# A change to a kernel

A Trainium2 kernel in raw Bass. Each change is traced through the code before it is run; then its result is given, and at the end why.

## The inputs

From the reference program:

~~~python
D_MODEL = 1024
BATCH = 1
SEQ = 256
DEPTH = 2
CTX_LEN = 256
GRID_W = 64
FOURIER_WIDTH = D_MODEL // 4
FOURIER_GROUPS = 4
FOURIER_GROUP_DIM = FOURIER_WIDTH // FOURIER_GROUPS
POOL_WINDOWS = (2, 4, 8, 16)
POOL_WIDTH = D_MODEL // 4
POOL_GROUP_DIM = POOL_WIDTH // len(POOL_WINDOWS)
HEAD_DIM = 64
Q_WIDTH = D_MODEL // 2
N_HEADS = Q_WIDTH // HEAD_DIM
N_KV_HEADS = N_HEADS // 4
GQA_GROUP = N_HEADS // N_KV_HEADS
KV_WIDTH = N_KV_HEADS * HEAD_DIM
ROPE_THETA = 10000.0
ROPE_AX_FREQS = HEAD_DIM // 4
Q_BLOCK = 128
N_BRANCHES = 3
OFF_P = FOURIER_WIDTH
OFF_Q = OFF_P + POOL_WIDTH
OFF_K = OFF_Q + Q_WIDTH
OFF_V = OFF_K + KV_WIDTH
OFF_G = OFF_V + KV_WIDTH
IN_COLS = OFF_G + N_BRANCHES * D_MODEL
PEER_HEADS = 8
PEER_KEYS = 128
PEER_EXPERTS = PEER_KEYS * PEER_KEYS
PEER_TOPK = 16
PEER_KEY_DIM = 128
PEER_QDIM = 2 * PEER_KEY_DIM
PEER_CHUNK = 128
EPS = 1e-6
MIX_WIDTH = 2 * D_MODEL
BLOCK = 128
SWA_HEADS = (MIX_WIDTH // 4) // HEAD_DIM
SWA_WINDOW = 128
def setup_inputs(seed=0):
    out = dict(first_inputs(seed))
    for name, value in second_inputs(seed + 1).items():
        if name != "x":
            out[name + "_2"] = value
    return out
def setup_inputs(seed=0):
    import zlib
    import numpy as np
    out = dict(_drawn_inputs(seed))
    spreads = {}
    factors = {'ctx': 2.732,
     'norm_mix': 4.743,
     'pool_scale': 6.209,
     'q_norm': 8.0,
     'k_norm': 8.0,
     'norm_ffn': 3.415,
     'swa_sinks_2': 8.0,
     'ssm_norm_w_2': 3.658,
     'norm_xq_w_2': 8.0,
     'norm_mem_w_2': 8.0}
    for name, (base, spread) in spreads.items():
        noise = np.random.default_rng([zlib.crc32(name.encode()), seed]).standard_normal(out[name].shape)
        drawn = base * np.exp(spread * noise) if base else spread * noise
        out[name] = jnp.asarray(drawn.astype(out[name].dtype))
    for name, factor in factors.items():
        out[name] = (out[name] * factor).astype(out[name].dtype)
    return out
~~~

## The kernel

This version passes the check below. Parts that the changes do not touch are left out, as marked.

~~~python
from contextlib import ExitStack
from itertools import islice
import numpy as np
import concourse.bass as bass
from concourse import mybir
from concourse.alu_op_type import AluOpType as ALU
ACT = mybir.ActivationFunctionType
F32 = mybir.dt.float32
U32 = mybir.dt.uint32
I32 = mybir.dt.int32
AX = mybir.AxisListType.X
P = 128
DM = 1024
# ... lines 14 to 20 left out
SLOT = 4096
TOPK = 16
PEER_HEADS = 8
PICKS = PEER_HEADS * TOPK
# ... lines 25 to 48 left out
    def at(self, n):
        if self.watch:
            self.watch(n)
        return self.sem, self.base + n
    def now(self):
        return self.sem, self.total
# ... lines 55 to 78 left out
    row = (tok // 64).astype(np.float32)[:, None] * inv
# ... lines 80 to 90 left out
def build_kernel(nc, io, out):
# ... lines 92 to 95 left out
    stream = area("stream", 4 * DM).rearrange("p (t d) -> p t d", t=4)
# ... lines 97 to 100 left out
    mixed_v = mixed.rearrange("p (t d) -> p t d", t=4)
# ... lines 102 to 107 left out
    lent = area("lent", SLOT)
# ... lines 109 to 112 left out
    stats = area("stats", 64)
# ... lines 114 to 117 left out
    psum = nc.alloc_psum_tensor("psum", [P, 8, 512], F32)
    ident, ones, iota16 = common[:, 0:128], common[:, 128:256], common[:, 256:272]
# ... lines 120 to 122 left out
    read_v, read_a = signal("read_v"), signal("read_a")
    step_v, step_a = signal("step_v"), signal("step_a")
    ready_v, ready_a, ready_g = signal("ready_v"), signal("ready_a"), signal("ready_g")
# ... lines 126 to 139 left out
    kept = signal("kept")
# ... lines 141 to 150 left out
    plan = []
    guest_loads = set()
# ... lines 153 to 158 left out
    def merge_jobs(part):
        jobs = [(cb, br) for cb in range(2) for br in range(3)]
# ... lines 161 to 167 left out
    def plan_block(key, w, c0, c1):
        plan.append((key, (c1 - c0), [(0, P, w[:, c0:c1].rearrange("(k p) n -> p k n", p=P))]))
# ... lines 170 to 175 left out
    def plan_merge(l, part):
        for cb, br, gates, branches in merge_jobs(part):
            c0 = 512 * cb
            if gates:
                g0 = OFF_G + br * DM + c0
                plan_block(("gate", l, cb, br), io["w_in"][l], g0, g0 + 512)
            if branches and br < 2:
                plan_block(("branch", l, cb, br), io["fourier_w" if br == 0 else "pool_proj"][l], c0, c0 + 512)
            elif branches:
                w = io["attn_proj"][l]
                plan.append((("branch", l, cb, br), 512,
                             [(64 * h, 64, w[256 * h:256 * h + 256, c0:c0 + 512].rearrange("(c d) n -> d c n", d=64))
                              for h in range(2)]))
    def plan_out(l):
        for b in range(2):
            plan_block(("w_out", l, b), io["w_out"][l], 512 * b, 512 * b + 512)
        plan.append((("keys", l), 128, [(0, P, io["peer_keys"][l].rearrange("h s n k -> n (h s) k"))]))
        for b in range(4):
            plan_block(("wq", l, b), io["peer_wq"][l], 512 * b, 512 * b + 512)
    def plan_second(l):
        w = io["w_in_2"][l]
        ahead = W2_AHEAD if l == 0 else []
        for b in ahead:
            guest_loads.add(len(plan))
            plan_block(("w_in2", l, b), w, 512 * b, min(512 * b + 512, W2_TOKEN_COLS))
        for b in range(3):
            plan_block(("conv", l, b), w, W2_TOKEN_COLS + 512 * b, W2_TOKEN_COLS + 512 * b + 512)
        w_k = w.rearrange("(k p) n -> p k n", p=P)
        c0, n = 512 * W2_END, W2_TOKEN_COLS - 512 * W2_END
        plan.append((("end_dt", l), n + DT_COLS, [(0, P, w_k[:, :, c0:c0 + n], 0), (0, P, w_k[:, :, W2_COLS - DT_COLS:W2_COLS], n)]))
        for b in [b for b in W2_FIRST + W2_REST + W2_LAST if b not in ahead]:
            plan_block(("w_in2", l, b), w, 512 * b, min(512 * b + 512, W2_TOKEN_COLS))
        for half in range(2):
            for b in range(2):
                plan_block(("w_out2", l, b, half), io["w_out_2"][l][1024 * half:1024 * half + 1024, :],
                           512 * b, 512 * b + 512)
        plan_memory(l, ("w_mq_2", "w_mo_2"))
    def plan_memory(l, names):
        for name in names:
            for b in range(2):
                plan_block((name, l, b), io[name][l], 512 * b, 512 * b + 512)
    plan_ada()
    for _ in range(2):
        plan_w_in(0)
        if not guest_loads:
            plan_merge(0, "early")
            plan_merge(0, "late")
        else:
            n0 = len(plan)
# ... lines 225 to 228 left out
        if not guest_loads:
            first_guest = len(plan)
            guest_loads.add(first_guest)
    plan_w_in(1)
    n0 = len(plan)
# ... lines 234 to 242 stand in the diff
    for l in range(DEPTH):
        plan_memory(l, ("w_mk_2", "w_mv_2"))
    guest_loads.update(range(first_guest, len(plan)))
    after_gathers.append((len(plan), 3))
    plan_second(0)
# ... lines 248 to 250 left out
    slot_of = []
    last_user = []
    turn = 0
    in_slot = [None] * (RING + 2)
    for n_load, (_, _, load_parts) in enumerate(plan):
        if n_load in beside_ring:
# ... lines 257 to 263 stand in the diff
        last_user.append(in_slot[slot])
        in_slot[slot] = n_load
        arrived = landed[slot] if n_load else first_landed
        arrived.one(16 * len(load_parts))
        landing.append(arrived.now())
# ... lines 269 to 276 left out
    def slot_view(n):
        key, cols, parts = plan[n]
        k = parts[0][2].shape[1]
        place = beside_ring[n][1] if n in beside_ring else lent if slot_of[n] == 2 else ring[:, slot_of[n] * SLOT:(slot_of[n] + 1) * SLOT]
        return place[:, 0:k * cols].rearrange("p (k n) -> p k n", k=k)
    def issue_loads(sp, small=iter(()), each=4):
        while issued[0] < len(plan):
# ... lines 284 to 298 left out
            for p0, np_, src, *at in plan[n][2]:
# ... lines 300 to 304 left out
    def take(pe, key):
        n = len(used)
        assert plan[n][0] == key, (plan[n][0], key)
# ... lines 308 to 312 left out
    host = [None]
# ... lines 314 to 416 left out
    def setup_stage():
# ... lines 418 to 431 left out
        def sync(sp):
            sp.dma_start(common, io["common"]).then_inc(*packs_loaded.one(16))
# ... lines 434 to 459 left out
        with nc.Block() as block:
# ... lines 461 to 465 left out
            def _(pe):
                pe.wait_ge(*packs_loaded.now())
                for a, rows in enumerate(heights):
                    pe.transpose(psum[:, a, 0:rows], row_packs[0:rows, a, :], ident[0:rows, 0:rows]).then_inc(*products.one())
# ... lines 470 to 488 left out
    def load_inputs(sp):
        for t in range(2):
            sp.dma_start(stream[:, t, :], io["x"][0, t * P:t * P + P, :]).then_inc(*loaded.one(16))
            sp.dma_start(stream[:, 2 + t, :], io["ctx"][0, t * P:t * P + P, :]).then_inc(*loaded.one(16))
    small_queue = []
    def small_loads(sp):
        yield sp.dma_start(tables[:, 0:3584], io["first"]).then_inc(*small_loaded.one(16))
        for l in range(DEPTH):
            for g in range(4):
                c0 = (2 * l + g // 2) * P + 64 * (g % 2)
                yield sp.dma_start(pool_blocks[64 * (g % 2):64 * (g % 2) + 64, c0:c0 + 64],
                                   io["pool_w"][l, g]).then_inc(*small_loaded.one(16))
        for l in range(DEPTH):
            for j, name in enumerate(("q_norm", "k_norm")):
                yield sp.dma_start(head_gain[:, (2 * l + j) * HD:(2 * l + j + 1) * HD],
                                   io[name][l:l + 1, :].broadcast_to([P, HD])).then_inc(*small_loaded.one(16))
        r = 0
        for name in ("swa_sinks_2", "b_forget_2", "dt_bias_2", "a_log_2", "d_skip_2"):
            w = io[name].shape[1]
            for l in range(DEPTH):
                yield sp.dma_start(small_rows[:, r:r + w], io[name][l:l + 1, :].broadcast_to([P, w])).then_inc(*small_loaded.one(16))
# ... lines 510 to 517 left out
        for _ in islice(small_queue[0], 6):
            pass
    def rest_of_small(sp):
        for _ in small_queue[0]:
# ... lines 522 to 532 left out
    gains = [norm_cols[:, 16 * i:16 * i + 16].rearrange("p (k s) -> p k s", s=2) for i in range(2)]
# ... lines 534 to 543 left out
    def ada_stage(sync=None):
        open_stage()
        rows = soft[0:2, 0:512]
# ... lines 547 to 569 left out
        def turn(pe, b):
            pe.wait_ge(*ready_a.at(b + 1))
# ... lines 572 to 575 left out
        def tensor(pe):
            for b in range(ADA_FIRST):
                w = take(pe, ("ada", 0, b))
                if b >= 2:
                    pe.wait_ge(*ready_a.at(b - 1))
# ... lines 581 to 589 left out
        def vector(dve):
# ... lines 591 to 605 left out
            for k in range(KD):
                x = turned_s[0][:, k, :]
                dve.tensor_scalar(x, x, first_gain(0, k, 0), first_shift(0, k, 0), ALU.mult, ALU.add).then_inc(*step_v.one())
        def scalar(act):
            for b in range(ADA_FIRST):
# ... lines 611 to 613 left out
                act.copy(rows, psum[0:2, b % 2, :]).then_inc(*ready_a.one())
                if b == 1:
                    act.wait_ge(*loaded.at(64))
                    for t in range(4):
                        act.activation(mixed_v[:, t, :], stream[:, t, :], ACT.Square,
                                       accum_out=stats[:, t:t + 1]).then_inc(*gated.one())
# ... lines 620 to 627 left out
            for k in range(KD):
                x = turned_s[1][:, k, :]
                act.activation(x, x, ACT.Identity, scale=first_gain(0, k, 1), bias=first_shift(0, k, 1)).then_inc(*step_a.one())
# ... lines 631 to 674 left out
        def host(self, stage, pace=None, target=0, limit=None, then_rows=None):
# ... lines 676 to 743 left out
    def gates_of(gate_list, row0=0):
# ... lines 745 to 752 left out
        def vector(dve):
            for i, (w, s, k) in enumerate(gate_list):
                if i >= 3:
                    dve.wait_ge(*products.at(i - 2))
                dve.tensor_scalar(diag[i % 3], ident, mods_v[:, 8 * (2 + 3 * w) + k, s:s + 1], None, ALU.mult).then_inc(*ready_v.one())
# ... lines 758 to 805 left out
    def first_gain(which, k, s):
        return norm_cols[:, 16 * which + 2 * k + s:16 * which + 2 * k + s + 1]
    def first_shift(which, k, s):
        j = (0 if which == 0 else 3) * 8 + k
        return mods[:, 2 * j + s:2 * j + s + 1]
    def inverse_root(dve, dst, sums, scratch, count):
        w = dst.shape[1]
        v, y, t = (scratch[:, w * i:w * i + w] for i in range(3))
        chain(dve, step_v, dve.tensor_scalar(v, sums, 1.0 / count, NORM_EPS, ALU.mult, ALU.add))
        chain(dve, step_v, dve.tensor_scalar(y.bitcast(I32), v.bitcast(I32), 1, None, ALU.logical_shift_right))
        chain(dve, step_v, dve.tensor_scalar(y.bitcast(I32), y.bitcast(I32), -1.0, float(0x5F3759DF), ALU.mult, ALU.add))
        for i in range(3):
            chain(dve, step_v, dve.tensor_tensor(out=t, in0=y, in1=y, op=ALU.mult))
# ... lines 819 to 830 stand in the diff
                act.wait_ge(*products.at(g + 1))
                for q in range(4):
                    k, t = 4 * (g % 2) + q, tiles[g // 2]
                    ins = act.activation(turned_s[t // 2 if place is None else place][:, k, (t % 2) * P:(t % 2) * P + P], psum[:, g % nb, q * P:q * P + P], ACT.Identity,
                                         scale=gain(k, t), bias=shift(k, t) if shift else 0.0)
                ins.then_inc(*read_a.one())
        def vector(dve):
# ... lines 838 to 847 stand in the diff
                if hosted():
                    continue
                dve.wait_ge(*products.at(g + 1))
                for q in range(4):
                    k, t = 4 * (g % 2) + q, tiles[g // 2]
                    ins = dve.tensor_scalar(turned_s[t // 2 if place is None else place][:, k, (t % 2) * P:(t % 2) * P + P], psum[:, g % nb, q * P:q * P + P],
                                            gain(k, t), shift(k, t) if shift else 0.0, ALU.mult, ALU.add)
                ins.then_inc(*read_v.one())
        def tensor(pe):
            for g in range(2 * n):
                t = tiles[g // 2]
                yield g + 1
                pe.wait_ge(*ready_v.at(g // 2 + 1))
                if g >= nb:
# ... lines 862 to 868 stand in the diff
        open_stage()
        nb = banks()
        def tensor(pe):
            for g, (sources, _) in enumerate(groups):
                yield g + 1
                if g >= nb and hosted():
                    pe.wait_ge(*read_a.at(g - nb + 1))
                elif g >= nb:
                    pe.wait_ge(*(read_v if g % 2 == 0 else read_a).at((g - nb) // 2 + 1))
                for q, src in enumerate(sources):
                    mm = pe.transpose(psum[:, g % nb, q * P:q * P + P], src, ident)
                mm.then_inc(*products.one())
        def vector(dve):
            for g in range(0, len(groups), 2):
# ... lines 883 to 886 left out
                for c0, w, dst, scale in groups[g][1]:
                    src = psum[:, g % nb, c0:c0 + w]
# ... lines 889 to 895 left out
        def scalar(act):
            for g in range(len(groups)) if hosted() else range(1, len(groups), 2):
                yield g + 1
                act.wait_ge(*products.at(g + 1))
                for c0, w, dst, scale in groups[g][1]:
                    src = psum[:, g % nb, c0:c0 + w]
# ... lines 902 to 906 left out
    class RawTurn:
        def __init__(self, gain, home, tiles=(0, 1)):
            self.gain, self.home, self.tiles = gain, home, tiles
            self.groups = [(half, t) for half in range(2) for t in tiles]
            self.count = len(self.groups)
        def tensor(self, pe):
            for i, (half, t) in enumerate(self.groups):
                for q in range(4):
                    k = 4 * half + q
                    mm = pe.transpose(psum[:, i, q * P:q * P + P], stream[:, t, k * P:k * P + P], ident)
# ... lines 917 to 925 left out
        def vector(self, dve):
            for i, (half, t) in enumerate(self.groups[:-1]):
                dve.wait_ge(*products.at(i + 1))
                for q in range(4):
                    k = 4 * half + q
                    ins = dve.tensor_scalar(self.home[:, k, t * P:t * P + P], psum[:, i, q * P:q * P + P],
                                            self.gain(k, t), None, ALU.mult)
                ins.then_inc(*read_v.one())
            dve.wait_ge(*ready_a.at(2))
        def scalar(self, act):
# ... lines 936 to 939 left out
            for q in range(4):
                k = 4 * half + q
                ins = act.activation(self.home[:, k, t * P:t * P + P], psum[:, i, q * P:q * P + P], ACT.Copy, scale=self.gain(k, t))
# ... lines 943 to 945 left out
        def squares(self, act):
            for t in range(2):
                act.activation(mixed_v[:, t, :], stream[:, t, :], ACT.Square,
                               accum_out=stats[:, t:t + 1]).then_inc(*ready_a.one())
    roots = stats[:, 60:62]
    roots_row = mixed[:, 2048:2304]
    roots_diag = mixed[:, 2304:2560].rearrange("p (t n) -> p t n", t=2)
    def roots_ahead(copies=()):
        def vector(dve):
            inverse_root(dve, roots, stats[:, 0:2], stats[:, 32:38], DM)
            for t in range(2):
                dve.tensor_scalar(roots_diag[:, t, :], ident, roots[:, t:t + 1], None, ALU.mult).then_inc(*ready_v.one())
# ... lines 958 to 961 left out
            for dst, src, t in copies:
                act.activation(dst, src, ACT.Copy, scale=roots[:, t:t + 1])
        def tensor(pe):
            pe.wait_ge(*ready_v.at(2))
            for t in range(2):
# ... lines 967 to 973 stand in the diff
        for job in jobs:
            keys, kind, items, lhs, dst = job
            for it in items:
                adding = isinstance(dst, tuple)
                groups.append((job, it, "v" if adding or kind == "scaled" or (len(groups) % 2 == 0 and not beside and not hosted()) else "a"))
        order = {"v": turn.count - 1 if turn else 0, "a": 1 if turn else 0}
        nth = []
        for _, _, e in groups:
            order[e] += 1
            nth.append(order[e])
        last = len(groups) - len(jobs[-1][2])
        def after(g):
            return g + 1 if beside and g >= last else g
        def product(g):
            return products.at((turn.count if turn else 0) + after(g) + 1)
        def tensor(pe):
            g = 0
            if turn:
                turn.tensor(pe)
            for job in jobs:
                keys, kind, items, lhs, dst = job
                if beside and job is jobs[-1]:
                    n = len(items)
                    pe.wait_ge(*read_a.at(nth[g + n - 7]))
                    beside[2](pe, ((g + n) % 8, (g + n + 1) % 8))
                weights = []
                for j, key in enumerate(keys):
                    n = len(used) + j
                    assert plan[n][0] == key, (plan[n][0], key)
# ... lines 1003 to 1005 left out
                for j, w in enumerate(weights):
                    pe.wait_ge(*landing[len(used)])
                    for q, it in enumerate(items):
                        b = g + q
                        yield b + 1
                        if ahead and len(ahead) > 2 and b == 3:
                            ahead[2](pe)
                        if ahead and len(ahead) > 2 and b == 7:
                            pe.wait_ge(*emptied.at(1))
                        if j == 0 and b >= nb:
                            pe.wait_ge(*(read_v if groups[b - nb][2] == "v" else read_a).at(nth[b - nb]))
                        for kk in range(w.shape[1]):
                            k, cols = k0 + kk, w.shape[2]
                            if turn and b == 0 and k % 4 == 0:
                                turn.await_half(pe, k // 4)
                            if kind == "rows":
                                mm = pe.matmul(psum[:, b % nb, 0:cols], lhs(k, it), w[:, kk, :],
                                               start=k == 0, stop=k == k_total - 1)
                            else:
                                rhs = lhs(k, None)
                                mm = pe.matmul(psum[:, b % nb, 0:rhs.shape[1]], w[:, kk, it * P:it * P + P], rhs,
                                               start=k == 0, stop=k == k_total - 1)
                        if j == len(weights) - 1:
                            mm.then_inc(*products.one())
# ... lines 1030 to 1036 stand in the diff
        def vector(dve):
            if beside:
                beside[0](dve, (len(groups) % 8, (len(groups) + 1) % 8), last)
                return
            if turn:
                turn.vector(dve)
            if ahead:
                ahead[0](dve)
            for g, (job, it, e) in enumerate(groups):
# ... lines 1046 to 1051 left out
                if isinstance(dst, tuple):
                    how, gate, c0 = dst
                    x = stream[:, it, c0:c0 + 512]
                    if how == "scaled":
                        dve.scalar_tensor_tensor(out=x, in0=psum[:, g % nb, :], scalar=gate(it), in1=x,
                                                 op0=ALU.mult, op1=ALU.add).then_inc(*read_v.one())
                    elif gate is None:
                        dve.tensor_tensor(out=x, in0=psum[:, g % nb, :], in1=x, op=ALU.add).then_inc(*read_v.one())
                    else:
                        tmp = heads[:, 2048 + 512 * (g % 4):2560 + 512 * (g % 4)]
                        dve.tensor_tensor(out=tmp, in0=psum[:, g % nb, :], in1=gate(it)[:, c0:c0 + 512],
# ... lines 1063 to 1065 left out
                else:
# ... lines 1067 to 1070 left out
                    if job[1] == "scaled":
                        dve.scalar_tensor_tensor(out=d, in0=psum[:, g % nb, 0:256], scalar=scale, in1=roots_row,
                                                 op0=ALU.mult, op1=ALU.mult).then_inc(*read_v.one())
                        continue
                    dve.tensor_scalar(d, psum[:, g % nb, 0:d.shape[1]], scale, None, ALU.mult).then_inc(*read_v.one())
        def scalar(act):
            others = beside[1](act) if beside else iter(())
            if turn:
                turn.scalar(act)
            if ahead:
                ahead[1](act)
            for g, (job, it, e) in enumerate(groups):
                if e != "a":
                    continue
                for _ in range(2):
                    next(others, None)
# ... lines 1087 to 1092 left out
                act.activation(d, psum[:, g % nb, 0:d.shape[1]], ACT.Copy, scale=scale).then_inc(*read_a.one())
            for _ in others:
                pass
        run_stage(tensor, vector, scalar, sync)
    def normed(k, t):
        return turned_s[t // 2][:, k, (t % 2) * P:(t % 2) * P + P]
    proj1 = proj[:, 0:2 * 1280].rearrange("p (t n) -> p t n", t=2)
    context_kv = proj[:, 2560:3072].rearrange("p (t n) -> p t n", t=2)
    sims_area = proj[:, 3072:7168]
    row_slots = ([lent[:, DM * u:DM * u + DM] for u in range(4)]
                 + [turned[:, DM * u:DM * u + DM] for u in range(2)]
                 + [proj[:, 7168 + DM * u:8192 + DM * u] for u in range(2)] + [heads[:, DM:2 * DM]])
# ... lines 1105 to 1111 left out
    def branch_stage(l, s):
# ... lines 1113 to 1153 left out
            for u, ch in enumerate(units):
                yield 2 * len(units) + 2 * u + 2
                act.wait_ge(*products.at(2 * len(units) + 2 * u + 2))
                act.activation(pool_t[s][:, ch, :], psum[:, 2 * u + 1, 0:256], ACT.Copy,
                               scale=column("pool_scale", 2 * l + ch)).then_inc(*read_a.one())
# ... lines 1159 to 1164 stand in the diff
    def rotate_work(l, tiles, base, cos, sin, axes, gains):
        f = HD // (2 * axes)
        work = ([sims_area[:, 1536 + 640 * i:2176 + 640 * i] for i in range(2)] if gains else
                [heads[:, 2048 + 640 * i:2688 + 640 * i] for i in range(2)])
        def paired(v):
            return v.rearrange("p (c h d) -> p h c d", h=2, d=HD)
        def halves(v):
            return v.rearrange("p (h c d) -> p h c d", h=2, d=HD)
        def vector(dve):
# ... lines 1174 to 1180 stand in the diff
                if gains:
                    a = work[0].rearrange("p (h d) -> p h d", d=HD)[:, h0:10, :]
                    chain(dve, step_v, dve.tensor_tensor(out=a, in0=xh, in1=xh, op=ALU.mult))
                    chain(dve, step_v, dve.tensor_reduce(stats[:, h0:10], a, AX, ALU.add))
                    inverse_root(dve, stats[:, 10 + h0:20], stats[:, h0:10], stats[:, 24:24 + 3 * n], HD)
                    chain(dve, step_v, dve.tensor_tensor(
                        out=xh, in0=xh, in1=stats[:, 10 + h0:20].unsqueeze(2).broadcast_to([P, n, HD]), op=ALU.mult))
# ... lines 1188 to 1216 left out
    def attention_stage(units, temps, wide, filler=(), sync=None):
# ... lines 1218 to 1263 left out
        def tensor(pe):
            filling, done = fill(pe), 0
            for i in range(n + 3):
                if i < n:
                    u = units[i]
                    yield nth_product(i, 0)
                    if i >= deep:
                        pe.wait_ge(*ready_a.at(i - deep + 1))
# ... lines 1272 to 1303 left out
        def vector(dve):
            for i in range(n + 4):
                if i < n:
# ... lines 1307 to 1313 left out
                    if u.get("mask") is not None:
                        dst = s_buf[i % 2][:, 0:keys]
                        if i >= 2:
                            dve.wait_ge(*ready_a.at(i - 1))
                        if u.get("shift") is not None:
                            chain(dve, step_v, dve.scalar_tensor_tensor(out=dst, in0=src, scalar=u["shift"], in1=u["mask"],
                                                                        op0=ALU.add, op1=ALU.add))
# ... lines 1321 to 1329 left out
                if 1 <= i <= n:
# ... lines 1331 to 1333 left out
                    dve.wait_ge(*ready_a.at(j + 1))
# ... lines 1335 to 1346 left out
                        ins = dve.tensor_copy(mk["dst"], product(j, mk))
                    ins.then_inc(*read_v.one())
        def scalar(act):
            emptying, done = empty(act), 0
            for i in range(n + 4 if hosted() else n + 2):
# ... lines 1352 to 1354 left out
                if i < n:
# ... lines 1356 to 1365 left out
                    act.activation(p_buf[i % 3][:, 0:keys], src, ACT.Exp, bias=neg, accum_out=total).then_inc(*ready_a.one())
# ... lines 1367 to 1387 left out
    def merge_stage(l, s, part="all", place=None, beside=None):
        open_stage()
        deep = banks() // 2
        tiles = [2 * s, 2 * s + 1]
        jobs = merge_jobs(part)
        place = s if place is None else place
# ... lines 1394 to 1441 left out
        def vector(dve):
            others = beside(dve) if beside else iter(())
            for q, ((cb, br, gates, branches), t) in enumerate(units):
# ... lines 1445 to 1453 left out
                kept = attention_gate[:, t % 2, 512 * cb:512 * cb + 512]
                if gates:
                    dve.wait_ge(*read_a.at(q + 1))
                if not branches:
                    dve.tensor_scalar(kept, tanh[q % 2], 1.0, None, ALU.add).then_inc(*read_v.one())
# ... lines 1459 to 1462 left out
                branch = psum[:, 2 * (q % deep) + 1, :]
# ... lines 1464 to 1688 left out
    def softmax_work(t):
        def vector(dve):
# ... lines 1691 to 1695 left out
            dve.wait_ge(*ready_a.at(1))
# ... lines 1697 to 1701 left out
        def scalar(act):
            yield None
            act.wait_ge(*ready_v.at(1))
            act.activation(probs_g[:, t, :], top, ACT.Exp).then_inc(*ready_a.one())
        return vector, scalar
    def topk_stage(l, t, beside=None):
        marked = 9 if beside else 0
        tensor, others = beside(l) if beside else (None, None)
# ... lines 1710 to 1768 left out
    class RowWork:
# ... lines 1770 to 1780 left out
        def place(self, row):
# ... lines 1782 to 1805 left out
        def host(self, stage, row_us, limit=4 * PICKS, parted=False):
            self.row_us, self.limit, self.owed, self.parted = row_us, limit, 0.0, parted
            stage()
        def keep(self, dve, t):
            dve.tensor_copy(kept_row, mixed_v[:, t, :]).then_inc(*kept.one())
            dve.wait_ge(*kept.now())
# ... lines 1812 to 1844 left out
        def scalar_rows(self, act, stop):
            while self.row_act < stop:
# ... lines 1847 to 1861 left out
                act.activation(diags[n % DIAGS], ident, ACT.Copy, scale=dots[:, j:j + 1]).then_inc(diag_ready.sem, 1)
# ... lines 1863 to 1901 left out
    tile_done = {}
# ... lines 1903 to 1907 left out
    def rows_beside_keys(pool, wq0, rows):
        pool.wait_ge(*picked_first.now())
        pool.wait_ge(*used[wq0])
        for row in range(rows):
            issue_row(pool, rows_used.total + row, 0, 0, row)
        begun[0] = rows
    def rows_beside_picks(pool, sums, keys_done, rows):
        pool.wait_ge(*keys_done)
        for row in range(begun[0], rows):
            issue_row(pool, rows_used.total + row, 0, 0, row)
        pool.wait_ge(sums.added.sem, sums.adds(sums.count))
        for row in range(rows, rows + 3):
            issue_row(pool, rows_used.total + row, 0, 0, row)
        begun[0] = rows + 3
    def experts_stage(s, gelu_row, guests, sync=None, follows=None):
        first, picked0 = rows_used.total, 2 * gather_count[0]
        gather_count[0] += 1
        def gather(pool, row, tile0, first, picked0, early):
            r, back = first + row, row_before[first + row]
            t, which, j = tile0 + row // (2 * PICKS), row // PICKS % 2, row % PICKS
            if which == 0 and j == (2 * TOPK if row < PICKS and early else 0):
# ... lines 1929 to 1935 left out
            if row < MORE_ROWS and slot_no[r] == ROWS - 1:
                pool.wait_ge(kept.sem, picked0 + 1)
            issue_row(pool, r, t, which, j)
        ahead = begun[0]
        def gpsimd(pool):
            for row in range(ahead, 4 * PICKS):
# ... lines 1942 to 1962 left out
            @block.sync
            def _(sp):
                issue_loads(sp)
                if stored.total:
                    sp.wait_ge(*stored.now())
# ... lines 1968 to 1979 stand in the diff
            groups.append(([src[:, 512:640]], [(0, 128, k_t[:, j * P:j * P + P], 1.0)]))
        turn_stage(groups)
    def first_attention(s, sync=None):
        q_t, k_t = heads[:, 2048:3072].rearrange("p (c t) -> p c t", c=4), heads[:, 3072:3584]
        tiles = (2 * s, 2 * s + 1)
        key_tiles = [0, 1, 2, 3] if s == 0 else [2, 3]
        def values(k, half):
            if k < 2:
                return proj1[:, k, 1152 + 64 * half:1216 + 64 * half]
            return context_kv[:, k - 2, 128 + 64 * half:192 + 64 * half]
        units = []
        for t in tiles:
            for half in range(2):
                for c in range(4):
                    rows = slice(64 * half, 64 * half + 64)
                    span = slice((t % 2) * P, (t % 2) * P + P)
                    units.append(dict(
                        keys=P * len(key_tiles), scores=[(q_t[rows, c, span], k_t[rows, 0:P * len(key_tiles)])],
                        outputs=[dict(values=lambda k, half=half: values(k, half), p0=64 * half, np=64, c0=0, w=128,
                                      turned=True, dst=attn_t[s][rows, c, span])]))
        wide = P * len(key_tiles)
        attention_stage(units, sims_area[:, 0:7 * wide], wide, sync=sync)
    cos1 = tables[:, 3328:3456].rearrange("p (t d) -> p t d", t=2)
    sin1 = tables[:, 3456:3584].rearrange("p (t d) -> p t d", t=2)
    def attention_base(s):
        def base(t):
            if s == 0 and t >= 2:
# ... lines 2007 to 2014 stand in the diff
            return normed(k, t) if place is None else turned_s[place][:, k, (t % 2) * P:(t % 2) * P + P]
        def store(t, b):
            if s == 0 and t >= 2:
                return context_kv[:, t - 2, :]
            return proj1[:, t % 2, 512 * b:min(512 * b + 512, 1280)]
        linear_stage([([("w_in", l, b)], "rows", tiles + [2, 3] if b == 2 and with_context else tiles, lhs,
                       lambda t, b=b: store(t, b)) for b in range(3)], sync=sync)
    def mix_latents(l, sync):
        tiles = [0, 1, 2, 3]
        return [lambda: project(l, 0, True, None, sync), lambda: branch_stage(l, 0),
                lambda: merge_stage(l, 0, "early", beside=rotate_work(l, tiles, attention_base(0), cos1, sin1, 2, True)),
                lambda: turn_heads(0, tiles), lambda: first_attention(0), lambda: merge_stage(l, 0, "late")]
    def mix_context_first(l):
        return [lambda: project(l, 1, False, None), lambda: branch_stage(l, 1), lambda: merge_stage(l, 1, "first")]
    def mix_context_last(l):
        tiles = [2, 3]
        return [lambda: rotate_stage(l, tiles, attention_base(1), cos1, sin1, 2, True),
                lambda: turn_heads(1, tiles), lambda: first_attention(1), lambda: merge_stage(l, 1, "last")]
    def mix_early(l):
        def last_of_tables():
            branch_stage(l, 0)
            tables_read.append(products.now())
# ... lines 2037 to 2047 stand in the diff
                lambda: linear_stage([([("w_out", l, b)], "rows", tiles, normed, ("add", lambda t: gate_row(0, s), 512 * b))
                                      for b in range(2)], ahead=memory_root() if l == 1 else None),
                lambda: norm_stage(tiles, lambda k, t: first_gain(1, k, s), lambda k, t: first_shift(1, k, s)),
                lambda: turn_back(s), lambda: keys_stage(l, s)]
    def first_block():
# ... lines 2053 to 2056 left out
        project_, branch, merge, turn, attend, merge_late = mix_latents(0, await_small)
        host[0] = sums
        sums.host(project_, 3.0)
        sums.host(branch)
        sums.host(merge, 2.75)
        sums.host(turn)
# ... lines 2063 to 2065 left out
        turn, out_, norm, back, keys = to_keys(0, 0)
        sums.host(turn)
        sums.host(out_, 2.5)
        sums.host(norm)
        sums.host(back)
        wq0 = len(used) + 1
        sums.host(keys, 2.0, then_rows=lambda pool: rows_beside_keys(pool, wq0, 4))
        keys_done = products.now()
        sums.host(lambda: last_picks(0, 0, after=lambda dve: keep_second_modulation(dve, sums)), None, sums.count,
                  then_rows=lambda pool: rows_beside_picks(pool, sums, keys_done, 6))
        host[0] = None
        def beside(stages, row_us, limit=4 * PICKS):
            return [(stage, row_us, limit) for stage in stages]
        wide, slim = (1.2, 0.45), (0.4, 0.4)
        search = lambda l, t: beside([lambda: topk_stage(l, t)], slim, 2 * PICKS)
        experts_stage(0, gate_row(0, 0), [begun[0]] + beside([lambda: probabilities(0), lambda: expert_gates(range(2))] + mix_context_first(0), wide) + [PICKS] + search(0, 1)
                      + beside(mix_context_last(0) + to_keys(0, 1), (1.6, 1.0))
# ... lines 2083 to 2093 stand in the diff
        sums.host(out_, 1.8)
        sums.host(lambda: rest_of_second(sums, 24, 40, 4), None, 32)
        sums.host(norm)
        sums.host(back)
        wq0_ = len(used) + 1
        sums.host(keys, 3.4, then_rows=lambda pool: rows_beside_keys(pool, wq0_, 6))
        keys_done_ = products.now()
        sums.host(lambda: last_picks(1, 0, after=lambda dve: add_rest_of_second(dve, sums, 40, 48, 6)), None, sums.count,
                  then_rows=lambda pool: rows_beside_picks(pool, sums, keys_done_, 9))
        host[0] = None
        experts_stage(0, gate_row(1, 1), [begun[0], (lambda: memory_keys(0), wide, 4 * PICKS, True)]
                      + beside([lambda: probabilities(0), lambda: expert_gates(range(1))], wide)
                      + [(lambda: memory_values(0), wide, 4 * PICKS, True), PICKS]
                      + beside([lambda: topk_stage(1, 1, keys_beside_search)], slim, 2 * PICKS)
                      + [(lambda: memory_values(1), wide, 4 * PICKS, True), (second_ahead, wide, 4 * PICKS, True)])
# ... lines 2109 to 2133 left out
    def load_second(sp):
        sp.dma_start(tables[:, 0:2304], io["second"]).then_inc(*loaded.one(16))
        for t in range(2):
            sp.dma_start(stream[:, 2 + t, :], io["mem_2"][0, t * P:t * P + P, :]).then_inc(*loaded.one(16))
    memory_k = [lifted[:, 0:2048], stream[:, 2:4, :].rearrange("p t d -> p (t d)")]
    memory_v = [lifted[:, 2048:4096], heads[:, 2048:4096]]
    def memory_root():
        def vector(dve):
            dve.wait_ge(*ready_a.at(2))
            inverse_root(dve, stats[:, 18:20], stats[:, 2:4], stats[:, 32:38], DM)
            for t in (2, 3):
                dve.tensor_scalar(mixed_v[:, t, :], stream[:, t, :], stats[:, 16 + t:17 + t], None, ALU.mult).then_inc(*ready_v.one())
        def scalar(act):
            act.wait_ge(*loaded.now())
            for t in (2, 3):
                act.activation(mixed_v[:, t, :], stream[:, t, :], ACT.Square,
                               accum_out=stats[:, t:t + 1]).then_inc(*ready_a.one())
# ... lines 2151 to 2202 left out
    def second_ahead():
# ... lines 2204 to 2230 left out
        def scalar(act):
# ... lines 2232 to 2238 left out
            for j in range(2):
                yield 2 + j
                act.wait_ge(*products.at(j + 1))
                act.copy(mixed_v[:, 3, 512 * j:512 * j + 512], psum[:, 2 + j, :]).then_inc(*read_a.one())
# ... lines 2243 to 2250 left out
        for _ in waiting:
            pass
    def small_work(l):
# ... lines 2254 to 2261 left out
        def vector(dve, banks, products_before):
            def step(ins):
                chain(dve, step_v, ins)
            dve.wait_ge(*ready_a.at(1))
# ... lines 2266 to 2271 left out
            dve.wait_ge(*ready_a.at(2))
# ... lines 2273 to 2310 left out
        def finish(dve, c):
            dve.wait_ge(*ready_a.at(2 + c + 1))
# ... lines 2313 to 2315 left out
        def scalar(act):
            act.activation(a_row, a_log[l], ACT.Exp).then_inc(*ready_a.one())
            act.wait_ge(*ready_v.at(1))
            act.activation(e, e, ACT.Exp).then_inc(*ready_a.one())
            yield
            for c in range(12):
# ... lines 2322 to 2324 left out
                act.activation(tanh[c % 4], conv[:, c, :], ACT.Tanh).then_inc(*ready_a.one())
# ... lines 2326 to 2342 left out
    def second_attention(l):
# ... lines 2344 to 2372 left out
        for t in range(2):
            seen = P * (t + 1)
            for half in range(2):
                for c in range(4):
                    rows = slice(64 * half, 64 * half + 64)
# ... lines 2378 to 2383 left out
        for t in range(2):
            seen = P * (t + 1)
            for h in range(8):
                rows = slice(64 * (h % 2), 64 * (h % 2) + 64)
# ... lines 2388 to 2404 left out
    def ssm_stage(l, y_t):
# ... lines 2406 to 2436 left out
        def tensor(pe):
            others = first_half(pe)
# ... lines 2439 to 2479 left out
        def vector(dve):
# ... lines 2481 to 2488 left out
            for h in range(16):
                dve.wait_ge(*ready_a.at(h + 1))
# ... lines 2491 to 2523 left out
        def scalar(act):
# ... lines 2525 to 2530 left out
            for h in range(16):
# ... lines 2532 to 2545 left out
                act.activation(decay[h % 2], decay[h % 2], ACT.Exp, scale=-1.0).then_inc(*ready_a.one())
        run_stage(tensor, vector, scalar)
    def mean_square():
        squares = turned.rearrange("p (t d) -> p t d", t=2)
        def scalar(act):
            for t in range(2):
                act.activation(squares[:, t, 0:1024], y_v[:, t, 1024:2048], ACT.Square,
                               accum_out=stats[:, t:t + 1]).then_inc(*ready_a.one())
        def vector(dve):
            dve.wait_ge(*ready_a.at(2))
            inverse_root(dve, stats[:, 16:18], stats[:, 0:2], stats[:, 32:38], DM)
        return vector, scalar
    def second_layer(l):
        home = second_home(l)
        turn_mix = RawTurn(lambda k, t: column("norm_mix_w_2", 8 * l + k), home, (0, 1) if l else (1,))
        def token_jobs(blocks, tiles=(0, 1)):
            return [([("w_in2", l, b)], "rows", list(tiles), second_normed(l),
                     lambda t, b=b: (proj2[:, t, 512 * b:min(512 * b + 512, W2_TOKEN_COLS)], roots[:, t:t + 1])) for b in blocks]
        ahead = W2_AHEAD if l == 0 else []
# ... lines 2565 to 2571 left out
        linear_stage(token_jobs([b for b in W2_REST if b not in ahead]), small_work(l))
# ... lines 2573 to 2597 left out
        linear_stage([([("w_mq_2", l, b)], "scaled", [0, 1, 2, 3], lambda k, _: turned_s[0][:, k, :],
                       lambda c, b=b: (q_t[:, 4 * b + c, :], 256 ** -0.5)) for b in range(2)],
                     sync=fetch_memory, ahead=roots_ahead(),
                     turn=RawTurn(lambda k, t: column("norm_xq_w_2", 8 * l + k), turned_s[0]))
# ... lines 2602 to 2612 left out
    def final_stage():
        open_stage()
        gain = lifted[:, 0:DM]
        def sync(sp):
            sp.dma_start(gain, io["final_norm_w_2"].rearrange("(a d) -> a d", a=1).broadcast_to([P, DM]))\
              .then_inc(*loaded.one(16))
            for t in range(2):
                sp.wait_ge(*ready_v.at(t + 1))
                sp.dma_start(out[0, t * P:t * P + P, :], mixed_v[:, t, :]).then_inc(*stored.one(16))
            sp.wait_ge(*stored.now())
        def scalar(act):
            for t in range(2):
                act.activation(mixed_v[:, t, :], stream[:, t, :], ACT.Square,
                               accum_out=stats[:, t:t + 1]).then_inc(*ready_a.one())
        def vector(dve):
            dve.wait_ge(*ready_a.at(2))
            inverse_root(dve, stats[:, 16:18], stats[:, 0:2], stats[:, 32:38], DM)
            dve.wait_ge(*loaded.at(16))
            for t in range(2):
                dve.scalar_tensor_tensor(out=mixed_v[:, t, :], in0=stream[:, t, :], scalar=stats[:, 16 + t:17 + t],
                                         in1=gain, op0=ALU.mult, op1=ALU.mult).then_inc(*ready_v.one())
# ... lines 2634 to 2644 left out
def kernel(**inputs):
# ... lines 2646 to 2650 left out
    arrays, io = {}, {}
    named = {name: inputs[name] for name in _INS}
    named.update(zip(("common", "first", "second"), shape_constants()))
    for name, a in named.items():
        a = _np.ascontiguousarray(a)
        arrays[f"in_{name}_dram"] = a
        io[name] = nc.dram_tensor(f"in_{name}_dram", a.shape, _mybir.dt.from_np(a.dtype), kind="ExternalInput").ap()
# ... lines 2658 to 2662 left out
~~~

## The check

Each version is built for the chip and then run in the instruction-level simulator with its race detector on. The run must end, and the outputs must be finite and agree with the reference within bounds. A version can fail by a data race, a semaphore race, a deadlock, NaN or inf, wrong values, a read of memory that it has not written, or a refusal by the build. The simulator fills memory that was never written with NaN and refuses most reads of bytes that still belong to an earlier tile.

## Change 1, to the kernel above

~~~diff
--- before.py
+++ after.py
@@ -234,9 +234,9 @@
     plan_merge(1, "first")
     branches_beside(n0, 1)
     plan_merge(1, "kept")
+    plan_block(("w_in_kv", 1), io["w_in"][1], 1024, 1280)
     guest_loads.update(range(first_guest, len(plan)))
     after_gathers = [(len(plan), 2)]
-    plan_block(("w_in_kv", 1), io["w_in"][1], 1024, 1280)
     plan_merge(1, "late")
     plan_out(1)
     first_guest = len(plan)
@@ -257,7 +257,7 @@
             slot = beside_ring[n_load][0]
         else:
             skips = plan[n_load][0] == ("conv", 0, 0) or plan[n_load][0][0] == "wq" and plan[n_load][0][2] == 3
-            turn = (turn + (2 if skips and n_load not in guest_loads else 1)) \
+            turn = (turn + (3 if plan[n_load][0] == ("branch", 1, 0, 2) else 2 if skips and n_load not in guest_loads else 1)) \
                 % (2 if n_load in guest_loads else RING)
             slot = turn
         slot_of.append(slot)
@@ -819,12 +819,14 @@
             chain(dve, step_v, dve.scalar_tensor_tensor(out=t, in0=t, scalar=-0.5, in1=v, op0=ALU.mult, op1=ALU.mult))
             chain(dve, step_v, dve.scalar_tensor_tensor(out=dst if i == 2 else y, in0=t, scalar=1.5, in1=y,
                                                         op0=ALU.add, op1=ALU.mult))
-    def norm_stage(tiles, gain, shift, place=None, sync=None):
+    def norm_stage(tiles, gain, shift, place=None, sync=None, scratch=lambda t: mixed_v[:, t, :], after=()):
         open_stage()
         n, nb = len(tiles), banks()
         def scalar(act):
+            for done in after:
+                act.wait_ge(*done)
             for i, t in enumerate(tiles):
-                act.activation(mixed_v[:, t, :], stream[:, t, :], ACT.Square,
+                act.activation(scratch(t), stream[:, t, :], ACT.Square,
                                accum_out=stats[:, t:t + 1]).then_inc(*ready_a.one())
             for g in range(2 * n) if hosted() else range(1, 2 * n, 2):
                 yield g + 1
@@ -838,10 +840,11 @@
             for i0 in range(0, n, 2):
                 t = tiles[i0]
                 yield 5.0
-                dve.wait_ge(*ready_a.at(i0 + 2))
-                inverse_root(dve, stats[:, 16 + t:18 + t], stats[:, t:t + 2], stats[:, 32:38], DM)
-                for t in tiles[i0:i0 + 2]:
-                    dve.tensor_scalar(mixed_v[:, t, :], stream[:, t, :], stats[:, 16 + t:17 + t], None,
+                w = min(2, n - i0)
+                dve.wait_ge(*ready_a.at(i0 + w))
+                inverse_root(dve, stats[:, 16 + t:16 + t + w], stats[:, t:t + w], stats[:, 32:38], DM)
+                for t in tiles[i0:i0 + w]:
+                    dve.tensor_scalar(scratch(t), stream[:, t, :], stats[:, 16 + t:17 + t], None,
                                       ALU.mult).then_inc(*ready_v.one())
             for g in range(0, 2 * n, 2):
                 yield 5.0, g + 1
@@ -862,7 +865,7 @@
                     pe.wait_ge(*(read_v if g % 2 == 0 else read_a).at((g - nb) // 2 + 1))
                 for q in range(4):
                     k = 4 * (g % 2) + q
-                    mm = pe.transpose(psum[:, g % nb, q * P:q * P + P], mixed_v[:, t, k * P:k * P + P], ident)
+                    mm = pe.transpose(psum[:, g % nb, q * P:q * P + P], scratch(t)[:, k * P:k * P + P], ident)
                 mm.then_inc(*products.one())
         run_stage(tensor, vector, scalar, sync)
     def turn_stage(groups, sync=None):
@@ -967,7 +970,7 @@
                 mm = pe.matmul(psum[:, 7, t * P:t * P + P], ones, roots_diag[:, t, :], start=True, stop=True)
             mm.then_inc(*filled.one())
         return vector, scalar, tensor
-    def linear_stage(jobs, beside=None, sync=None, ahead=None, turn=None):
+    def linear_stage(jobs, beside=None, sync=None, ahead=None, turn=None, hold=False):
         open_stage()
         nb = banks()
         groups = []
@@ -1030,7 +1033,7 @@
                     if j < len(weights) - 1:
                         mm.then_inc(*half_used.one())
                         release(half_used)
-                    else:
+                    elif not hold:
                         release()
                     k0 += w.shape[1]
                 g += len(items)
@@ -1159,6 +1162,8 @@
         run_stage(tensor, vector, scalar)
     def rotated(t):
         return sims_area[:, 2816 + 640 * (t % 2):3456 + 640 * (t % 2)]
+    def key_place(l, t):
+        return mixed_v[:, 3 if l == 1 and t == 2 else t, 0:640]
     def rotate_stage(*args):
         open_stage()
         run_stage(vector=rotate_work(*args))
@@ -1174,7 +1179,7 @@
             for t in tiles:
                 x = base(t)
                 n = x.shape[1] // HD
-                dst = rotated(t) if gains and n == 10 else mixed_v[:, t, 0:640]
+                dst = rotated(t) if gains and n == 10 else key_place(l, t)
                 h0 = 10 - n
                 xh = x.rearrange("p (h d) -> p h d", d=HD)
                 yield 5.0
@@ -1968,12 +1973,12 @@
         rows_used.total += PICKS * 4
         gathers_done[0] += 1
         begun[0] = until_kept
-    def turn_heads(s, tiles):
+    def turn_heads(s, tiles, l=0):
         q_t, k_t = heads[:, 2048:3072].rearrange("p (c t) -> p c t", c=4), heads[:, 3072:3584]
         groups = []
         for t in tiles:
             j = t - 2 * s
-            src = rotated(t) if j < 2 else mixed_v[:, t, 0:640]
+            src = rotated(t) if j < 2 else key_place(l, t)
             if j < 2:
                 groups.append(([src[:, c * P:c * P + P] for c in range(4)],
                                [(0, 512, q_t[:, :, j * P:j * P + P], HD ** -0.5)]))
@@ -2007,8 +2012,8 @@
                 return context_kv[:, t - 2, 0:128]
             return proj1[:, t % 2, 512:1152]
         return base
-    def input_norm(l, tiles, place=None, sync=None):
-        norm_stage(tiles, lambda k, t: first_gain(0, k, t // 2), lambda k, t: first_shift(0, k, t // 2), place, sync)
+    def input_norm(l, tiles, place=None, sync=None, **others):
+        norm_stage(tiles, lambda k, t: first_gain(0, k, t // 2), lambda k, t: first_shift(0, k, t // 2), place, sync, **others)
     def project(l, s, with_context, place, sync=None):
         tiles = [2 * s, 2 * s + 1]
         def lhs(k, t):
@@ -2037,11 +2042,19 @@
         return [lambda: input_norm(l, [0, 1], 1), lambda: project(l, 0, False, 1), last_of_tables,
                 lambda: merge_stage(l, 0, "first", 1), lambda: rotate_stage(l, [0, 1], attention_base(0), cos1, sin1, 2, True),
                 lambda: turn_heads(0, [0, 1]), lambda: merge_stage(l, 0, "kept", 1)]
+    def context_keys(l, t, hold):
+        def norm():
+            if hold:
+                assert host[0].row > 2 * PICKS
+                input_norm(l, [t], scratch=lambda _: mixed_v[:, 3, :], after=(tile_done[t], kept.now()))
+            else:
+                input_norm(l, [t])
+        return [norm,
+                lambda: linear_stage([([("w_in_kv", l)], "rows", [t], normed, lambda t: context_kv[:, t - 2, :])], hold=hold),
+                lambda: rotate_stage(l, [t], attention_base(0), cos1, sin1, 2, True),
+                lambda: turn_heads(0, [t], l)]
     def mix_late(l):
-        return [lambda: input_norm(l, [2, 3]),
-                lambda: linear_stage([([("w_in_kv", l)], "rows", [2, 3], normed, lambda t: context_kv[:, t - 2, :])]),
-                lambda: rotate_stage(l, [2, 3], attention_base(0), cos1, sin1, 2, True),
-                lambda: turn_heads(0, [2, 3]), lambda: first_attention(0, load_second), lambda: merge_stage(l, 0, "late")]
+        return context_keys(l, 3, False) + [lambda: first_attention(0, load_second), lambda: merge_stage(l, 0, "late")]
     def to_keys(l, s):
         tiles = [2 * s, 2 * s + 1]
         return [lambda: turn_mixed(s, HALVED),
@@ -2083,11 +2096,11 @@
                       + beside([lambda: topk_stage(0, 2)], (0.4, 0.6)), follows=1)
         early = mix_early(1)
         experts_stage(1, gate_row(0, 1), beside([second_modulation] + early[:4], wide) + [PICKS] + search(0, 3)
-                      + beside(early[4:], wide))
+                      + beside(early[4:], wide) + beside(context_keys(1, 2, True), (0.4, 0.65)))
         sums = ModulationSums("middle_sums", [(1, b) for b in range(6, ADA_BLOCKS)],
                               [(c0, i - 4) for i, c0 in enumerate((1024, 1536, 3072, 3584, 1024, 1536))])
         host[0] = sums
-        for stage, pace in zip(mix_late(1), (None, 2.6, None, None, 4.8, 2.0)):
+        for stage, pace in zip(mix_late(1), (None, 1.3, None, None, 4.8, 2.0)):
             sums.host(stage, pace)
         turn, out_, norm, back, keys = to_keys(1, 0)
         sums.host(turn)
~~~

### Trace

**Step 1. Hunks in order.**
- The `w_in_kv` load moves before `guest_loads.update` and before `after_gathers`, so it becomes a guest load.
- `("branch", 1, 0, 2)` advances `turn` by 3.
- `norm_stage` gains `scratch` and `after`, and an odd tile count through `w`. Touched: `mixed_v`, `stats`, `ready_a`.
- `linear_stage` gains `hold`, which omits the final `release()`.
- `key_place` puts layer 1's tile 2 keys in `mixed_v[:, 3, 0:640]`. The rotate and `turn_heads` use it.
- `context_keys` splits context tiles 2 and 3. Tile 2 runs beside `experts_stage(1, ...)`, tile 3 in `mix_late(1)`.
- The second pace goes from 2.6 to 1.3.

**Step 2. Ring slots.** Guest loads take `turn` modulo 2, so `w_in_kv` lands in slot 0 or 1, never in `lent` (slot 2), which the gathered rows occupy through `row_slots`. That is needed, since it now loads during the gathers. The value of `RING` is left out; the test `slot_of[n] == 2` suggests 3. With 3 slots and a last earlier guest in slot 1, the old slots were kv 2 and branch 0. The new ones are kv (1+1)%2 = 0 and branch (0+3)%3 = 0. The branch keeps its old slot, and so do the loads behind it. If the earlier guest was in slot 0, the branch shifts from 2 to 1, but the assignment still goes through the `last_user` record. Either way `last_user.append(in_slot[slot])` names kv as the branch's predecessor. The issuing wait is in left-out lines of `issue_loads`.

**Step 3. Does `hold` break the load count?** `take` and `linear_stage` index by `len(used)`. The held stage uses n and leaves `len(used)` at n. No `take` lies between: `rotate_stage`, `turn_heads` and the tile 3 norm read no planned weights. The second linear stage asserts `plan[n][0] == key` with the same key and waits on the same `landing[n]`. It then releases once. The branch load, if it shares the slot, follows that release, so the weights survive the second read. No cycle follows: the branch is consumed only in the later `merge_stage(l, 0, "late")`. kv's own slot predecessor is an earlier guest, consumed by the early stages ahead of `context_keys`.

**Step 4. One-tile norm by hand.** With tiles=[2], n=1: ACT squares tile 2 into `scratch` and accumulates into `stats[:, 2:3]`, so `ready_a` rises by 1. DVE has w=min(2,1)=1 and waits `ready_a.at(1)`. The old `i0 + 2` would have waited for 2. The destination is `stats[:, 18:19]`, the sums are `stats[:, 2:3]`, and scratch columns 32, 33, 34 come from w=1 inside `inverse_root`. One `tensor_scalar` raises `ready_v` to 1. PE runs g=0 and 1, each waiting `ready_v.at(1)`. Hosted ACT evacuates both groups after `products.at(1)` and `at(2)`. For tile 3 the columns are 3 and 19. Counts agree.

**Step 5. Is `stream[:, 2]` final when read?** `gather` maps row to `tile0 + row // (2 * PICKS)`; tile 2 owns rows 0 to 255 and tile 3 owns 256 to 511. The norm is built only under `assert host[0].row > 2 * PICKS`, and ACT first waits `tile_done[2]`. Where that entry is set is left out. A missing entry would stop the build, but earlier guests (`early[4:]`) consume further rows beyond the search limit of 256. ACT is in order, so the wait in front covers the Square. DVE's reread of the tile follows through `ready_a`.

**Step 6. May `mixed_v[:, 3, :]` be overwritten while tile 3's rows run?** `keep` copies `mixed_v[:, t, :]` into `kept_row`, increments `kept`, and waits for it. ACT's Square waits `kept.now()`, evaluated at build inside `norm()`, after row 256 was emitted. So the copy is complete before the overwrite. That tile 3's dots then read `kept_row` sits in left-out lines; the copy and the gather's wait on `kept` agree with it. The wait names an increment already issued, so it does not stall ACT forever.

**Step 7. Later writers of `mixed_v[:, 3]`.** DVE normalises into it after `ready_a`; PE transposes it after `ready_v`. Rotate on DVE then writes columns 512 to 639. That needs the norm's transposes finished: ACT's evacuation waited on their products, and linear used those results on PE, before `context_kv` existed. The hosted stage boundary that makes DVE see ACT's `context_kv` write is left out. `turn_stage.tensor` shows no wait on DVE's rotate either, so ordering across stages belongs to that machinery. In `mix_late`, tile 3's Square reuses the same columns after the tile 2 transpose. That lies beyond the experts stage, and its end synchronisation is again not printed.

**Step 8. Other buffers of the early work.** `normed(k, 2)` is `turned_s[1][:, k, 0:128]`. The early stages read `turned_s[1]` through place 1, ending with merge "kept". ACT overwrites it only after `products` of transposes issued later on PE; the Trainium skill's TensorE page states that matmuls complete in program order, so the merge's reads are over. Row slots use only `turned[:, 0:2048]`; if `turned_s[1]` is the second half, as the names suggest, they do not meet. Context values go to `proj[:, 2560:2816]`, below `sims_area` at 3072 and row slots at 7168. Rotate scratch is `sims_area[:, 1536:2176]`, clear of `rotated` at 2816 and up. The key lands in `heads[:, 3328:3456]`, beside j=0,1 at 3072:3328 and clear of the row slot 1024:2048.

**Step 9. Tile 2 key and consumers.** n=128/64=2, h0=8; the statistics are columns 8:10, 18:20 and 24:30. The norm's column 18 was consumed by DVE itself before this. `turn_heads(0, [2], 1)` has j=2, reads `key_place(1, 2)`, the same bytes rotate wrote, and gives one group. For l=0 the default returns `mixed_v[:, t, 0:640]` as before. `first_attention` with s=0 reads key tiles 0 to 3 and both rows of `context_kv`; tile 2's come from the experts stage, tile 3's from `mix_late`. No half is missing.

**Step 10. Gains and list lengths.** Tile 2 needs layer 1's shift and scale for s=1. `second_modulation` is the first guest; `middle_sums` adds only blocks 6 upward, and the old `mix_late` norm was its first hosted stage. So the first blocks were already required then. `mix_late` yields 4+2=6 stages for 6 paces. Operands stay ordinary SBUF and PSUM forms; the one-column `[P,1]` operands are legal.

**Step 11. Weighing.** No printed line gives a fault. The riskiest access is ACT's Square into `mixed_v[:, 3, :]` while tile 3's experts run, closed by `after=(tile_done[t], kept.now())` together with `keep`. The remaining doubt is left-out code: the row work's use of `mixed_v` in the second half, and hosted stage boundaries. If those fail, a data race would be met first. The forecast is a pass.

Verdict before the run: it passes the check (chance of passing: 77 in 100).

### Result

The version passed the check. It also gave the right result on a Trainium2 chip.

## Why change 1 passed

A near version failed with a data race:

~~~text
RaceCondition: Single-core race (core 0)
WRITE(lent) without proper synchronization with prior op READ(lent) which is PE instruction #2566, but this WRITE is only synchronized with PE instructions through #2565. The current op is SDMA packets on SWDGE queue 0 (qPoolDynamic) engines 0,1,2,3,4,5,6,7,8,9,10,11,12,13,14,15 (#1065 on engine 0).
Prior Instruction I-18950 :  PE Matmult wait:S[read_a]>=260 out=[dt.float32@psum_set+1024:[[4096, 128], [1, 256]]] in=[dt.float32@turned_set:[[4096, 128], [1, 256]], dt.float32@lent_set:[[4096, 128], [1, 128]]] start_tensor_calc=True stop_tensor_calc=False tile_size=(128, 128) tile_position=(0, 0) 
[cut]
~~~

From that version to this one:

~~~diff
--- before.py
+++ after.py
@@ -258,5 +258,5 @@
         else:
             skips = plan[n_load][0] == ("conv", 0, 0) or plan[n_load][0][0] == "wq" and plan[n_load][0][2] == 3
-            turn = (turn + (2 if skips and n_load not in guest_loads else 1)) \
+            turn = (turn + (3 if plan[n_load][0] == ("branch", 1, 0, 2) else 2 if skips and n_load not in guest_loads else 1)) \
                 % (2 if n_load in guest_loads else RING)
             slot = turn
~~~

Moving `w_in_kv` into the guest loads makes its own step wrap at 2 instead of at `RING`, and so shifts every ring load behind it by one slot. The place where that could break is `lent`, ring slot 2, which `row_slots` also gives to gathered rows.

Taking `RING` as 3 (its line is not printed), the last earlier guest in slot 1 and two loads in the "late" merge, the old order is kv 2, branches 0 and 1, `w_out` 2 and 0, keys 1, `wq` 2, 0, 1, then 0 by the skip of two. The first `wq` block is then the last reader of `lent`, and `pool.wait_ge(*used[wq0])` orders the gathers after it.

The near version steps by one: kv 0, branches 1 and 2, `w_out` 0 and 1, keys 2, `wq` 0, 1, 2, 1. A later `wq` block is now read from `lent`. Its message fits: an SWDGE WRITE(lent) is ordered through PE #2565 but not after #2566, a Matmult whose weights lie in `lent_set`. That this reader is `wq` block 2 is likely; the message names no block.

`3 if plan[n_load][0] == ("branch", 1, 0, 2)` gives (0 + 3) % 3 = 0 and restores the old phase. The rule comes from the code: a gather into `lent` beside the keys stage is ordered after that stage's reads only by Pool's waits.

The trace in hindsight. Step 2 decides the case; it recounts kv 0 and branch 0 correctly and sees that the old slots return.

Step 2 is false where it treats a shifted phase as safe because "the assignment still goes through the `last_user` record". That record lists ring loads; `rows_beside_keys` waits on `used[wq0]` instead, and a one-slot shift raced. Step 11 consequently names `mixed_v[:, 3, :]` as the riskiest access and leaves out `lent`.

Step 8 gives the rotate scratch as 1536:2176, but `work` has two areas, which together cover 1536:2816; they still end where `rotated` begins, so its conclusion stands. Of the other recounted numbers, 2560:2816, 3328:3456 and 24:30 hold. Steps 5, 6, 7 and 8 rested partly on left-out lines: where `tile_done` is set, the use of `kept_row`, hosted stage boundaries and the halves of `turned`. The pass settles those doubts for the simulator run; the correct chip result was reported separately.

To carry over. When a load is moved in or out of a rotating slot sequence, recount the slots of all later loads, and check every other writer of a shared slot against the wait that names its last reader.
